# A change to a kernel

A Trainium2 kernel in Tile. Each change is traced through the code before it is run; then its result is given, and at the end why.

## The inputs

From the reference program:

~~~python
D_MODEL = 1024
BATCH = 1
SEQ = 512
DEPTH = 2
EPS = 1e-6
D_FF = -(-8 * D_MODEL // (3 * 256)) * 256
POOL_WINDOWS = (2, 4, 8, 16)
POOL_WIDTH = D_MODEL // 2
POOL_GROUP = POOL_WIDTH // len(POOL_WINDOWS)
HGRN_HEADS = 4
HGRN_DK = 128
HGRN_DV = (D_MODEL // 2) // HGRN_HEADS
HGRN_CHUNK = 64
HGRN_KW = HGRN_HEADS * HGRN_DK
HGRN_VW = HGRN_HEADS * HGRN_DV
HYB_IN = POOL_WIDTH + 2 * HGRN_KW + 2 * HGRN_VW
HYB_OUT = POOL_WIDTH + HGRN_VW
DIL_GROUPS = ((128, 1), (512, 4), (2048, 16))
ATT_HEADS_PER_GROUP = 8
ATT_HEAD_DIM = 64
ATT_GROUP_WIDTH = ATT_HEADS_PER_GROUP * ATT_HEAD_DIM
N_ATT_HEADS = len(DIL_GROUPS) * ATT_HEADS_PER_GROUP
ATT_QKV = 3 * len(DIL_GROUPS) * ATT_GROUP_WIDTH
ATT_OUT = ATT_GROUP_WIDTH
REL_BUCKETS = 32
REL_MAX_DIST = 2048
N_HYB = (DEPTH + 1) // 2
N_ATT = DEPTH // 2
kernel_name = 'hybrid_pool_hgrn2_dilated_attn_trunk'
_drawn_inputs = setup_inputs
def setup_inputs(seed: int = 0) -> dict:
    key = jax.random.key(seed)
    ks = jax.random.split(key, 17)
    def nrm(k, shape, scale):
        return jax.random.normal(k, shape, jnp.float32) * scale
    D = D_MODEL
    return {
        'x': nrm(ks[0], (BATCH, SEQ, D), 1.0),
        'c': nrm(ks[1], (BATCH, D), 1.0),
        'ada_w': nrm(ks[2], (DEPTH, 2, D, 3 * D), D ** -0.5),
        'ada_b': nrm(ks[3], (DEPTH, 2, 3 * D), 0.01),
        'norm_pre': 1.0 + nrm(ks[4], (DEPTH, 2, D), 0.1),
        'norm_post': 1.0 + nrm(ks[5], (DEPTH, 2, D), 0.1),
        'ffn_w_in': nrm(ks[6], (DEPTH, D, 2 * D_FF), D ** -0.5),
        'ffn_w_out': nrm(ks[7], (DEPTH, D_FF, D), D_FF ** -0.5),
        'hyb_w_in': nrm(ks[8], (N_HYB, D, HYB_IN), D ** -0.5),
        'hyb_w_out': nrm(ks[9], (N_HYB, HYB_OUT, D), HYB_OUT ** -0.5),
        'pool_w': nrm(ks[10], (N_HYB, len(POOL_WINDOWS), POOL_GROUP, POOL_GROUP), POOL_GROUP ** -0.5),
        'pool_scale': 1.0 + nrm(ks[11], (N_HYB, POOL_WIDTH), 0.1),
        'hgrn_lb_logits': nrm(ks[12], (N_HYB, HGRN_KW), 1.0),
        'hgrn_out_norm': 1.0 + nrm(ks[13], (N_HYB, HGRN_DV), 0.1),
        'att_w_qkv': nrm(ks[14], (N_ATT, D, ATT_QKV), D ** -0.5),
        'att_w_out': nrm(ks[15], (N_ATT, ATT_OUT, D), ATT_OUT ** -0.5),
        'rel_bias': nrm(ks[16], (REL_BUCKETS, N_ATT_HEADS), 0.5),
    }
def setup_inputs(seed=0):
    import zlib
    import numpy as np
    out = dict(_drawn_inputs(seed))
    spreads = {}
    factors = {}
    for name, (base, spread) in spreads.items():
        noise = np.random.default_rng([zlib.crc32(name.encode()), seed]).standard_normal(out[name].shape)
        drawn = base * np.exp(spread * noise) if base else spread * noise
        out[name] = __import__('jax').numpy.asarray(drawn.astype(out[name].dtype))
    for name, factor in factors.items():
        out[name] = (out[name] * factor).astype(out[name].dtype)
    return out
~~~

## The kernel

This version passes the check below. Parts that the changes do not touch are left out, as marked.

~~~python
import math
from contextlib import ExitStack
import numpy as np
import concourse.bacc as bacc
import concourse.bass as bass
import concourse.tile as tile
from concourse import mybir
from concourse._compat import with_exitstack
from concourse.bass_utils import run_bass_kernel_spmd
F32 = mybir.dt.float32
F32R = mybir.dt.float32r
I32 = mybir.dt.int32
AF = mybir.ActivationFunctionType
ALU = mybir.AluOpType
P = 128
D = 1024
ND = D // P
T = 512
HT = T // 2
D_FF = 2816
NF = D_FF // P
# ... lines 22 to 27 left out
MAX_DIST = 2048
MASKED = -1e30
KA = D + 1
LEVELS = (1, 2, 4, 8, 16)
W0 = 259
VEC0, VEC1 = 383, 255
UNIT = 512
F_UNITS = 24
T_UNITS = 8
# ... lines 37 to 45 stand in the diff
WARM = 13, 5, 7
HEAD = 8
N_EARLY = 2
PRE = 1
# ... lines 50 to 59 stand in the diff
        self.used[name] = [False] * units
        self.free_at[name] = [0] * units
    def drop(self, name):
        assert not any(self.used[name]), name
# ... lines 64 to 74 stand in the diff
                if any(used[s : s + units]):
                    continue
                whole = units == 1 and name != "t" and not used[min(s ^ 1, n - 1)]
                key = (whole, max(self.free_at[name][s : s + units]), name, s)
                if best is None or key < best:
                    best = key
        if best is None:
            return None
        *_, name, s = best
        for i in range(s, s + units):
            self.used[name][i] = True
        return (name, s, units)
    def get(self, units, only=None):
        r = self.alloc(units, only)
        assert r is not None, (units, self.free_units(), {n: "".join(".x"[u] for u in v) for n, v in self.used.items()})
        return r
    def free(self, r):
        self.clock += 1
        name, s, units = r
        for i in range(s, s + units):
            assert self.used[name][i]
            self.used[name][i] = False
            self.free_at[name][i] = self.clock
    def ap(self, r, n=None):
        name, s, units = r
        n = units * UNIT if n is None else n
        return self.tiles[name][:, s * UNIT : s * UNIT + n]
class Banks:
    def __init__(self, tiles):
        self.tiles = tiles
        self.order = list(range(len(tiles)))
    def get(self):
        assert self.order, "no bank"
        return self.order.pop(0)
    def free(self, b):
        assert b not in self.order
        self.order.append(b)
# ... lines 112 to 147 left out
def trunk(ctx: ExitStack, tc: tile.TileContext, a: dict, out: bass.AP, last: int = 3):
    nc = tc.nc
    pe, act, dve, pool, sp = nc.tensor, nc.scalar, nc.vector, nc.gpsimd, nc.sync
    sb = ctx.enter_context(tc.tile_pool(name="sb", bufs=1))
    adp = ctx.enter_context(tc.tile_pool(name="ad", bufs=3))
    psp = ctx.enter_context(tc.tile_pool(name="ps", bufs=1, space=bass.MemoryType.PSUM))
    drp = ctx.enter_context(tc.tile_pool(name="dr", bufs=1, space=bass.MemoryType.DRAM))
    ar, rr, tr = Arena(), Arena(), Arena()
    tr.add("t", sb.tile([P, T_UNITS * UNIT], F32, tag="t", name="t"), T_UNITS)
    ar.add("f", sb.tile([P, F_UNITS * UNIT], F32, tag="f", name="f"), F_UNITS)
    rr.add("r", sb.tile([P, R_UNITS * UNIT], F32R, tag="r", name="r"), R_UNITS)
    rr.add("o", sb.tile([P, O_UNITS * UNIT + 48], F32R, tag="o", name="o")[:, O_OFF : O_OFF + O_UNITS * UNIT], O_UNITS)
    ctx.enter_context(tc.tile_pool(name="far", bufs=1, side="right")).tile([P, 24], F32, tag="pad", name="pad")
    swings = [{"pool": None, "of": None, "units": u, "name": z, "side": side} for z, u, side in (("s", SWING, "left"), ("z", SWING2, "right"))]
    n_swing = [0]
    def swing_to(*arenas):
        change = [(z, arena) for z, arena in zip(swings, arenas) if z["of"] is not arena]
        for z, _ in change:
            if z["of"] is not None:
                for i in range(len(z["units"])):
                    z["of"].drop(f"{z['name']}{i}")
                z["pool"].__exit__(None, None, None)
            z["of"] = None
        for z, arena in change:
            if arena is None:
                continue
            n_swing[0] += 1
            z["of"], z["pool"] = arena, tc.tile_pool(name=f"swing{n_swing[0]}", bufs=1, side=z["side"], reuse_waits="tile")
# ... lines 176 to 182 stand in the diff
    ident = cst[:, 0:128]
    ones = cst[:, 128:129]
    mhalf = cst[:, 132:148]
    s1 = cst[:, 160:192].rearrange("p (s k) -> p s k", s=4)
    gp = cst[:, 192:224].rearrange("p (s k) -> p s k", s=4)
    mods = cst[:, 224:320].rearrange("p (s c) -> p s c", s=4)
    vecs = cst[:, 320:400]
    npre = vecs[:, 0:32].rearrange("p (s k) -> p s k", s=4)
    npost = vecs[:, 32:64].rearrange("p (s k) -> p s k", s=4)
# ... lines 192 to 204 left out
    newest, marks = [None], []
    held = [None]
    def hold(*engines):
        held[0] = tc.manual_schedule(engines={z.engine for z in engines})
        held[0].__enter__()
    def release():
        held[0].__exit__(None, None, None)
    SYNC = mybir.DependencyInfo(mybir.DependencyClass.Sync, mybir.DependencyReason.DATA)
    NOSYNC = mybir.DependencyInfo(mybir.DependencyClass.NoSync, mybir.DependencyReason.DATA)
    def mm(bank, o, lhsT, rhs, start, stop):
        i = pe.matmul(o, lhsT, rhs, start=start, stop=stop, skip_group_check=True)
        ins = i.ins
        newest[0] = ins.name
        if start:
            first_of[bank] = ins.name
        else:
            tc.add_manual_dep(ins, first_of[bank], NOSYNC, reason="the bank's flags")
        return i
    def after(d, lag=3):
        if len(marks) >= lag:
            tc.add_manual_dep(d.ins, marks[-lag], NOSYNC, reason="no sooner than it is of use")
    turn = [0]
    share = [0]
    def sub(o, x, y, by=0, eng=None):
        turn[0] += 1
        if eng is None:
            eng = pool if by and turn[0] % by == 0 else dve
        eng.tensor_tensor(o, x, y, ALU.subtract)
    blocks = []
    def plan(ap, n):
        base = len(blocks)
        for i in range(n):
            blocks.append(ap[i])
        return base
    w_qf = plan(a["w_qf"], 8)
# ... lines 240 to 243 left out
    w_fi = [0, 0]
    w_fo = [0, 0]
    w_fi[0] = plan(a["w_fi"][0], 2 * NF)
    w_fo[0] = plan(a["w_fo"][0], NF)
    w_qk = plan(a["w_aqk"][0:6], 6)
    w_av = plan(a["w_av"], 12)
    w_qk2 = plan(a["w_aqk"][6:24], 18)
    w_ao = plan(a["w_ao"], 4)
# ... lines 252 to 269 stand in the diff
        if i >= 12:
            after(d, 2)
        raw[i] = r
        state["load"] += 1
# ... lines 274 to 280 stand in the diff
        if state["load"] <= i and not load_next():
            return False
        only = zones(i)
        if only == "h" and "h" not in rr.tiles:
            return False
        r = rr.alloc(2, only)
        q = rr.alloc(2, only) if r is not None else None
        if q is None:
            if r is not None:
                rr.free(r)
            return False
        hi, lo, w = rr.ap(r), rr.ap(q), ar.ap(raw[i])
        act.activation(hi, w, AF.Copy)
        sub(lo, w, hi.bitcast(F32), share[0], by)
        ar.free(raw.pop(i))
        split[i] = (r, q, hi, lo)
        state["split"] += 1
        return True
    def zones(i):
        for base, n, to in fixed:
            if base <= i < base + n:
                return to
        return None
    busy = [False]
    def weights(i):
        while state["split"] <= i:
            assert split_next(), ("weights", i, ar.free_units(), rr.free_units())
        while not busy[0] and state["split"] <= min(i + ahead["split"], state["load"] - 1) and split_next(ahead["r"]):
            pass
        while state["load"] <= i + ahead["load"] and load_next(ahead["f"]):
            pass
        return split[i][2], split[i][3]
    def weights_done(i):
        marks.append(newest[0])
        r, q, _, _ = split.pop(i)
        rr.free(r)
        rr.free(q)
# ... lines 318 to 327 left out
    def ada_half(k):
        s, j = divmod(ada["at"], 12)
        i = 2 * ada["at"] + k
# ... lines 331 to 333 left out
        w = ada["loaded"].pop(i)
        ada["next"] = i + 1
        return dve.scalar_tensor_tensor(w, w, 1.0, sil, ALU.mult, ALU.mult, accum_out=mods[:, s, 2 * j + k : 2 * j + k + 1])
    def ada_step(until):
        if ada["at"] >= min(until, 48):
            return
        s, j = divmod(ada["at"], 12)
        for k in range(2):
            ada_half(k)
        if j == 7:
            sc = mods[:, s, 0:16].rearrange("p (k two) -> p k two", two=2)[:, :, 0]
            dve.scalar_tensor_tensor(s1[:, s, :], sc, 1.0, npre[:, s, :], ALU.add, ALU.mult)
        elif j == 11:
            dve.tensor_tensor(gp[:, s, :], mods[:, s, 16:24], npost[:, s, :], ALU.mult)
        ada["at"] += 1
    def scale_of(k):
        dve.scalar_tensor_tensor(s1[:, 0, k : k + 1], mods[:, 0, 2 * k : 2 * k + 1], 1.0, npre[:, 0, k : k + 1], ALU.add, ALU.mult)
    def shift(s, k):
        return mods[:, s, 2 * k + 1 : 2 * k + 2]
# ... lines 353 to 360 stand in the diff
    sp.dma_start(c_row, a["c"])
    for k in range(ND):
        sp.dma_start(xT[:, k, :], a["x"][k])
    sp.dma_start(vecs, a["vecs"])
    sp.dma_start(ident, a["ident"])
    ada_load(0)
    ada_load(1)
    load_next()
    ada_load(2)
    load_next()
# ... lines 371 to 374 left out
    act.activation(c_row, c_row, AF.Silu)
    c_banks = [bk.get() for _ in range(2)]
# ... lines 377 to 379 left out
    for _ in range(PREWARM):
        mm(c_banks[1], bk[c_banks[1]][:, 0:P], warm, warm, True, True)
    for i, b in enumerate(c_banks):
        mm(b, bk[b], small[0:1, 0:1].broadcast_to([1, P]), c_row[:, i * T : (i + 1) * T], True, True)
    def keep_warm(n, b=None, of=None):
        own = b is None
        b = bk.get() if own else b
        of = warm if of is None else of
        for _ in range(n):
# ... lines 389 to 423 left out
    tc.add_manual_dep(ada_half(1).ins, newest_rstd[0], SYNC, reason="they would slow each other down")
# ... lines 425 to 436 left out
    for k in range(ND):
# ... lines 438 to 440 left out
        hi, lo = weights(w_qf + k)
# ... lines 442 to 450 left out
        for _ in range(1 + k % 2):
# ... lines 452 to 469 left out
    def project(i, bank, halves=None, done=True):
        hi, lo = weights(i)
        cols = slice(0, T) if halves is None else slice(halves * HT, (halves + 1) * HT)
        o = bk[bank][:, cols]
        for k in range(ND):
            wh, wl = hi[:, k * P : (k + 1) * P], lo[:, k * P : (k + 1) * P]
            mm(bank, o, wh, h_hi[:, k, cols], k == 0, False)
            mm(bank, o, wh, h_lo[:, k, cols], False, False)
            mm(bank, o, wl, h_hi[:, k, cols], False, k == ND - 1)
        if done:
            weights_done(i)
    def split_into(hi, lo, src):
        act.activation(hi, src, AF.Copy)
        sub(lo, src, hi.bitcast(F32))
    def advance(chain):
        return next(chain, False)
# ... lines 486 to 490 left out
        for n, _ in enumerate(work):
# ... lines 492 to 498 left out
    def finish_half(s, hf, banks4):
        tok = slice(hf * HT, (hf + 1) * HT)
        b0 = banks4[0]
        u_rs = [tr.get(1) for _ in range(4)]
        us = [tr.ap(r).rearrange("p (k t) -> p k t", k=2) for r in u_rs]
# ... lines 504 to 534 left out
        for i in range(1, 4):
            for j in range(2):
                u, y, g = gained(i, j)
                act.activation(u, y, AF.Copy, scale=g)
            bk.free(banks4[i])
        yield True
        r = row_rstd(acc)
        yield True
        spread(b0, r, 2)
        def update(i):
            dve.tensor_tensor(us[i], us[i], rows, ALU.mult)
        def add(i):
            x = xT[:, pair(i), tok]
            (pool if i < 2 else dve).tensor_tensor(x, x, us[i], ALU.add)
            sq[i] = square(x)
        update(0)
        update(1)
        add(0)
        update(2)
        update(3)
        add(2)
        add(1)
        add(3)
        acc = total(sq, (2, 1))
        yield True
        for i in range(PRE, 4):
            for j in range(2):
                k = 2 * i + j
                act.activation(us[i][:, j, :], xT[:, k, tok], AF.Copy, scale=s1[:, s + 1, k : k + 1])
        yield True
# ... lines 565 to 570 stand in the diff
            for j in range(2):
# ... lines 572 to 583 stand in the diff
        for i in range(1, 4):
            scaled(i)
            shifted(i - 1)
            if i == 1:
                yield True
        bk.free(b0)
        shifted(3)
    def finish_last(s, hf, banks4):
        tok = slice(hf * HT, (hf + 1) * HT)
        u_rs = [tr.get(1) for _ in range(4)]
        us = [tr.ap(r).rearrange("p (k t) -> p k t", k=2) for r in u_rs]
        halves = lambda i: bk[banks4[i]].rearrange("p (k t) -> p k t", k=2)
        sq = [tr.get(1) for _ in range(4)]
# ... lines 597 to 601 left out
        def gained(i, j):
            return us[i][:, j, :], halves(i)[:, j, :], gp[:, s, 2 * i + j : 2 * i + j + 1]
        def on_dve(i, j):
            u, y, g = gained(i, j)
            dve.tensor_scalar(u, y, g, None, ALU.mult)
        on_dve(0, 0)
        for i in (1, 2):
            dve.tensor_tensor(sqs[0], sqs[0], sqs[i], ALU.add)
# ... lines 610 to 623 left out
        for n, z in enumerate((sqs[3][:, 0, :], sqs[3][:, 1, :], acc)):
            for c in range(2):
                mm(b0, o[:, c : c + 1], z[:, c * P : (c + 1) * P], ones, n == 0 and c == 0, n == 2)
        r = rstd(o[:, 0:2], D, 2)
        if hf:
            keep_warm(LAST_WARM[1], of=ident)
        yield True
        spread(b0, r, 2)
        rows = o[:, 0:HT].unsqueeze(1).broadcast_to([P, 2, HT])
        rb = sqs[0][:, 0, :]
        dve.tensor_tensor(us[0], us[0], rows, ALU.mult)
        act.activation(rb, o[:, 0:HT], AF.Copy)
        for i, eng in ((0, dve), (3, pool), (1, dve), (2, dve)):
            by = rb.unsqueeze(1).broadcast_to([P, 2, HT]) if eng is pool else rows
            if i:
                eng.tensor_tensor(us[i], us[i], by, ALU.mult)
            x = xT[:, 2 * i : 2 * i + 2, tok]
            eng.tensor_tensor(x, x, us[i], ALU.add)
            sp.dma_start(out[hf, i], x)
        for r in (*u_rs, *sq):
            tr.free(r)
        for b in {b0, *banks4}:
            bk.free(b)
    def out_project(s, base, n, srcs, ada_until, late=None):
        sets = [late[0], None] if late else [[bk.get() for _ in range(4)] for _ in range(2)]
        tail = ENDS[s][0]
        def operand(i, hf):
# ... lines 651 to 659 stand in the diff
            hi, lo = (rr.ap(r)[:, j * n : (j + 1) * n] for j in range(2))
            split_into(hi, lo, ar.ap(srcs[i])[:, cols])
            if hf != 0:
                ar.free(srcs[i])
            return r, hi, lo
        def step(i, halves, g):
            hi, lo = weights(base + i)
            ghi, glo = g
            for d in range(ND):
                wh, wl = hi[:, d * P : (d + 1) * P], lo[:, d * P : (d + 1) * P]
                for n_pass, (w, z) in enumerate(((wh, ghi), (wh, glo), (wl, ghi))):
                    for hf in halves:
                        bnk = sets[hf][d // 2]
                        c0 = (d % 2) * HT
                        t0 = hf * HT if z.shape[1] == T else 0
                        mm(
                            bnk,
                            bk[bnk][:, c0 : c0 + HT],
                            w,
                            z[:, t0 : t0 + HT],
                            i == 0 and n_pass == 0 and d % 2 == 0,
                            i == n - 1 and n_pass == 2,
                        )
                        yield
        ops = {}
        def rest(hf):
            for i in range(n - tail, n):
                for j in range(i, min(i + (AHEAD_OPS if hf else 1) + 1, n)):
                    if (hf, j) not in ops:
                        ops[hf, j] = operand(j, hf)
                g = ops.pop((hf, i))
                if hf == 0 and i == n - 1:
                    ops[1, n - tail] = operand(n - tail, 1)
                yield from step(i, (hf,), g[1:])
                if hf:
                    weights_done(base + i)
                if g[0]:
                    rr.free(g[0])
        finish = finish_last if s == last else finish_half
        if late:
            work = rest(0)
            for i in range(late[1]):
                for _ in range(3 * ND):
                    next(work)
                late[5](i)
            late[2]()
            hold(pe, act, dve, pool)
            for _ in work:
                pass
            late[3]()
            chain = finish(s, 0, sets[0])
            advance(chain)
            late[4]()
            sets[1] = [bk.get() for _ in range(4)]
# ... lines 714 to 727 stand in the diff
        interleave(rest(1), finish(s, 0, sets[0]), ENDS[s][1])
        chain = finish(s, 1, sets[1])
        if s == last:
            while advance(chain):
                pass
            release()
# ... lines 734 to 739 stand in the diff
            for first in range(0, n, 3):
                group = range(first, min(first + 3, n))
                hls = [weights(base + i) for i in group]
                for k in range(ND):
                    for i, (hi, lo) in zip(group, hls):
# ... lines 745 to 751 stand in the diff
                    for i in group:
                        weights_done(base + i)
                    if group[-1] == n - 1:
                        release()
                    done(banks, group[-1] + 1)
        banks_a = [bk.get() for _ in range(n // 2)]
        interleave(some(0), chain, ENDS[s - 1][2])
        for _ in some(1):
            pass
    qp_r, ks_r, f_r = ([ar.get(2, z) for _ in range(2)] for z in ("s", "s", "z"))
    T2 = 2 * T
    QP, KS, FT = ([ar.ap(x) for x in y] for y in (qp_r, ks_r, f_r))
    e, q1, lb, lb1 = (lbw[:, 4 * i : 4 * i + 4] for i in range(4))
    after(dve.tensor_tensor(e, lbl, lbl, ALU.subtract), 2)
    act.activation(e, e, AF.Exp)
    dve.reciprocal(q1, e)
    dve.tensor_tensor(e, e, q1, ALU.mult)
    dve.tensor_tensor(lb, e, e, ALU.subtract)
    dve.tensor_scalar(lb, lb, 0.0, None, ALU.max)
    dve.tensor_scalar(lb1, lb, -1.0, 1.0, ALU.mult, ALU.add)
    for h in range(4):
        act.activation(QP[h // 2][:, (h % 2) * T : (h % 2 + 1) * T], bk[banks8[h]], AF.Silu)
        bk.free(banks8[h])
    for h in range(4):
        b = banks8[4 + h]
        sl = slice((h % 2) * T, (h % 2 + 1) * T)
# ... lines 778 to 824 left out
    def biases():
        n_all = VEC0 + 2 * VEC1
        r0, r1, r2 = ar.get(2, "z"), ar.get(2, "z"), ar.get(1)
# ... lines 828 to 831 left out
        at = 0
# ... lines 833 to 848 left out
    ahead.update(load=4, split=2, f=0, r=0)
# ... lines 850 to 863 left out
    def values_block(kk):
        hi, lo = weights(w_v + kk)
        for k in (2 * kk, 2 * kk + 1):
            wh, wl = hi[:, (k % 2) * T : (k % 2 + 1) * T], lo[:, (k % 2) * T : (k % 2 + 1) * T]
# ... lines 868 to 875 left out
        for _ in range(2 - kk // 2):
# ... lines 877 to 889 left out
    U = ar.ap(u_r, 4 * U_w).rearrange("p (g t) -> p g t", g=4)
# ... lines 891 to 905 left out
    parts = [None] * 4
# ... lines 907 to 911 left out
    def means(g):
        cur, at = U[:, g, :], 0
        for i in range(g + 1):
# ... lines 915 to 917 left out
            cur, at = nxt, 1 - at
# ... lines 919 to 928 left out
        parts[g] = (d_r, dh_r, dl_r)
# ... lines 930 to 939 left out
        act.activation(dd, bk[b], AF.Copy, scale=pscale[:, g : g + 1])
# ... lines 941 to 1000 left out
    def outputs(h):
# ... lines 1002 to 1006 left out
        o_r = o_of[h] = tr.get(1)
        o = tr.ap(o_r)
        sums = col(4)
# ... lines 1010 to 1013 left out
        tiles = lambda z: z.rearrange("p (c v) -> p c v", c=4)
# ... lines 1015 to 1042 left out
    ahead.update(load=9, split=4, f=4)
# ... lines 1044 to 1060 left out
        for to, of in stores:
            after(sp.dma_start(to, of), 1)
        ar.free(vec_r)
    ahead.update(load=14, split=4, f=4, r=0)
# ... lines 1065 to 1074 left out
    def between(i):
# ... lines 1076 to 1078 left out
        elif i == 1:
            gated_head(1)
            states(3)
        elif i == 2:
# ... lines 1083 to 1086 left out
            swing_to(ar, rr)
        elif i == 4:
            gated_head(2)
            gated_head(3)
        if i < 4:
            ada_step(20)
        if i == 3:
            ada_step(20)
    def end_of_mixer():
        release()
        for r in (*qp_r, *ks_r, *A_r, v_r):
            ar.free(r)
        for r in (*t_regions, *g_rs0):
            tr.free(r)
        while ada["at"] < 20:
            ada_step(20)
        share[0] = 3
        swing_to(rr, rr)
# ... lines 1105 to 1117 stand in the diff
                dve.tensor_tensor(ar.ap(g)[:, cols], tr.ap(sa)[:, cols], b, ALU.mult)
            tr.free(sa)
            g_rs.append(g)
        def from_head(banks, n):
            while len(g_rs) < min(n // 2, N_EARLY):
                z = [x[len(g_rs)] for x in banks]
                gated([bk[b][:, 0:HT] for b in z], [bk[b][:, HT:T] for b in z])
                for b in z:
                    bk.free(b)
            if n == n_head:
# ... lines 1128 to 1137 stand in the diff
                for b in z:
# ... lines 1139 to 1150 stand in the diff
        chain = ffn(1, 0, 32, chain)
    N_QK = 6
    def attention(s, chain):
        ahead.update(load=N_QK, split=N_QK - 1, f=8, r=0)
        head_rs = []
        def keep_qk(i, r, y, half=None):
            o = ar.ap(r)
            if i == 1:
                o = o if half is None else o[:, half * HT : (half + 1) * HT]
            else:
                o = o.rearrange("p (r i) -> p r i", r=4)
                o = o if half is None else o[:, :, half * HT // 4 : (half + 1) * HT // 4]
                y = y.rearrange("p (i r) -> p r i", r=4)
            if i % 2 == 0:
                act.activation(o, y, AF.Copy, scale=0.125)
            else:
                dve.tensor_copy(o, y)
        def from_head(banks, n):
            if n == N_QK:
                rr.closed.discard("o")
                swing_to(ar, ar)
            for i in range(len(head_rs), N_QK if n == N_QK else 2):
                r = ar.get(1, "f" if i < 2 else "s")
                for hf in range(2):
                    keep_qk(i, r, bk[banks[hf][i // 2]][:, (i % 2) * HT : (i % 2 + 1) * HT], hf)
                head_rs.append(r)
# ... lines 1177 to 1181 left out
        ahead.update(load=5, split=3, f=8, r=0)
        biases_of = {}
        def load_biases(pair):
            r = ar.get(3) if pair else first_biases
            t = ar.ap(r, 2 * (W0 + 256)).rearrange("p (h n) -> p h n", h=2)
            for rows, cols, base, step, n, pitch, width in skewed:
                of = bass.AP(base.tensor, base.offset + 2 * pair * pitch, [[step, n], [pitch, 2], [1, width]])
# ... lines 1189 to 1193 left out
        PT = [ar.ap(r).rearrange("p (s r q) -> p s r q", s=4, r=4) for r in pt_rs]
# ... lines 1195 to 1199 left out
        def values(g):
            vb = [bk.get() for _ in range(4)]
            for kk in range(4):
                hi, lo = weights(w_av + 4 * g + kk)
                for k in (2 * kk, 2 * kk + 1):
                    wh, wl = hi[:, (k % 2) * T : (k % 2 + 1) * T], lo[:, (k % 2) * T : (k % 2 + 1) * T]
# ... lines 1206 to 1240 left out
        def scores(pair, r):
# ... lines 1242 to 1262 left out
            for hh in range(2):
# ... lines 1264 to 1266 left out
                base = bias_t[:, hh, 255 + r : 256 + r]
                bias = bass.AP(base.tensor, base.offset, [list(base.ap[0]), [W0 - r, 2], [-1, 256]])
# ... lines 1269 to 1295 left out
        def weighted(pair, b, first, end):
            todo = []
# ... lines 1298 to 1304 left out
            for n, (g, x, js) in enumerate(todo):
                for hh in range(2):
                    head = 2 * pair + hh
                    ps = halves_of[hh]
                    if js:
                        base = PT[hh][:, js[0] - x, 0, 32 * js[0] : 32 * js[0] + 1]
                        rhs = bass.AP(base.tensor, base.offset, [list(base.ap[0]), [4 * P + 32, len(js)], [P, 4], [1, 32]])
                        o = bk[b][ps, js[0] * P : (js[-1] + 1) * P].rearrange("p (j i r) -> p j r i", j=len(js), r=4)
                    else:
                        rhs = PT[hh][:, 1 + g, x, 32 * first : 32 * end]
                        o = bk[b][ps, :].rearrange("p (i r) -> p i r", r=4)[:, 32 * first : 32 * end, x]
                    lhsT = VV[g][:, x, head * 64 : head * 64 + 64]
                    mm(b if hh == 0 else (b, 1), o, lhsT, rhs, n == 0, n == len(todo) - 1)
        o_rs = []
        def output(pair):
# ... lines 1320 to 1322 left out
            act.activation(ar.ap(r), bk[b], AF.Copy)
            bk.free(b)
            o_rs.append(r)
        load_biases(0)
        hold(pe)
# ... lines 1328 to 1332 left out
                fill_in()
                transposed(r)
                if r < 2:
                    scores(pair, r + 2)
            fill_in(8 if pair == 0 else 1)
            output(pair)
            fill_in(5 if pair == 0 else 1)
        ahead.update(load=14, split=4, f=2, r=0)
# ... lines 1341 to 1357 stand in the diff
            if i < 2:
                scores(3, i + 2)
            else:
                transposed(3)
        def first_half():
            late_b[0] = bk.get()
            weighted(3, late_b[0], 0, 2)
            split_late(0)
            release()
        def second_half():
            late_b[0] = bk.get()
            weighted(3, late_b[0], 2, 4)
        def end_of_mixer():
# ... lines 1371 to 1373 left out
            swing_to(rr, rr)
            ahead.update(load=14, split=14, f=2, r=4)
        chain = out_project(s, w_ao, 4, (), 44, (out_banks, 3, first_half, second_half, end_of_mixer, between))
        rr.used["h"] = [False] * 2 * ND
        rr.drop("h")
# ... lines 1379 to 1470 left out
~~~

## The check

Each version is built for the chip and then run in the instruction-level simulator with its race detector on. The run must end, and the outputs must be finite and agree with the reference within bounds. A version can fail by a data race, a semaphore race, a deadlock, NaN or inf, wrong values, a read of memory that it has not written, or a refusal by the build. The simulator fills memory that was never written with NaN and refuses most reads of bytes that still belong to an earlier tile. Tile gives a tile its slot at its first write; tiles of one tag take their slots in the order in which the code first writes them, while other ready work may be reordered; a deadlock over slots is found when the kernel is built. The race detector takes semaphore waits and drains, with what follows from them, as order. Queue order serves between TensorE's matmuls and transposes, except in the row-tile case below; on another engine it does not order a compute instruction's write after an earlier compute instruction's read, whatever the distance. It also counts as data races, when nothing orders them, two engines on one PSUM bank and 32-partition quadrant, reads included; two matmuls from different row tiles of one tiling mode into one bank and quadrant; and two Pool instructions in which different Q7 cores both read or both write the same 16 partitions, the cores being counted from each operand's start partition. A wait on an engine's compute instruction covers its earlier compute instructions. Most reads of SBUF or PSUM bytes last written under another tensor's name are refused, padding included.

## Change 1, to the kernel above

~~~diff
--- before.py
+++ after.py
@@ -37,9 +37,8 @@
 R_UNITS = 14
 O_UNITS = 4
 O_OFF, H_OFF = 28, 8
-SWING = (4, 4, 4, 4)
+SWING = (8, 4, 4)
 SWING2 = (4, 4, 4)
-N_SWING2 = sum(SWING2)
 AHEAD_OPS = 3
 ENDS = ((8, ((29, ''), (40, ''), (85, ''), (107, ''), (121, ''), (131, 'p'), (131, '')), ((42, 'p'), (76, 'pd'), (116, 'd'), (143, ''), (166, ''), (177, 'p'), (197, 'd'))), (7, ((18, ''), (35, ''), (78, ''), (100, ''), (109, ''), (109, 'p'), (118, '')), ((35, ''), (41, 'pdd'), (78, ''), (119, ''), (124, ''), (124, ''), (124, 'd'))), (4, ((1, ''), (11, ''), (45, ''), (74, ''), (77, 'dp'), (77, 'p'), (77, '')), ((64, 'd'), (88, 'pd'), (88, 'd'), (155, ''), (169, ''), (171, ''), (175, ''))), (4, ((19, 'p'), (38, ''), (85, '')), ()))
 PREWARM = 4
@@ -50,10 +49,13 @@
 LAST_WARM = 3, 5
 ADA = 14, 15
 EARLY = 7
+N_PLAIN = 7
+AHEAD_SEVEN, LOAD_SEVEN, RESERVE_SEVEN = 3, 6, 6
+QUARTERS = ("r", "s1", "s2")
 class Arena:
     def __init__(self):
         self.clock = 0
-        self.closed = {"h"}
+        self.closed = {"h", "x"}
         self.tiles, self.used, self.free_at = {}, {}, {}
     def add(self, name, tile, units):
         self.tiles[name] = tile
@@ -64,11 +66,14 @@
         for d in (self.tiles, self.used, self.free_at):
             del d[name]
     def free_units(self, name=None):
-        return sum(not u for n, t in self.used.items() for u in t if (n not in self.closed if name is None else name == n))
+        return sum(not u for n, t in self.used.items() for u in t if (n not in self.closed if name is None else name in (n, n[0])))
     def alloc(self, units, only=None):
         best = None
         for name, used in self.used.items():
-            if name[0] not in only or (len(only) > 1 and name in self.closed) if only else name in self.closed:
+            if isinstance(only, tuple):
+                if name not in only:
+                    continue
+            elif name[0] not in only or (len(only) > 1 and name in self.closed) if only else name in self.closed:
                 continue
             n = len(used)
             for s in range(0, n - units + 1, 1 if units == 1 else 2):
@@ -176,7 +181,7 @@
             p = z["pool"].__enter__()
             for i, u in enumerate(z["units"]):
                 name = f"{z['name']}{i}"
-                t = p.tile([P, u * UNIT], F32 if arena is ar else F32R, tag=name, name=f"swing{n_swing[0]}_{i}")
+                t = p.tile([P, u * UNIT + 64 * (name == "s0")], F32 if arena is ar else F32R, tag=name, name=f"swing{n_swing[0]}_{i}")
                 arena.add(name, t, u)
     bk = Banks([psp.tile([P, 512], F32, tag=f"bank{i}", name=f"bank{i}") for i in range(8)])
     cst = sb.tile([P, 512], F32, tag="cst", name="cst")
@@ -252,18 +257,23 @@
     w_fi[1] = plan(a["w_fi"][1], 2 * NF)
     w_fo[1] = plan(a["w_fo"][1], NF)
     del blocks[(28, 28 + 66, 28 + 66 + 40, len(blocks))[last] :]
+    n_side = {s: NF - ENDS[s][0] - ND - N_EARLY for s in (1, 3)}
     fixed = [(w_qk, 6, "rso"), (w_av, w_ao - w_av, "ro"), (w_ao, 2, "h")]
     for i in range(2):
-        fixed.append((w_fi[i] + HEAD, 2 * NF - HEAD, "rs"))
-        fixed.append((w_fo[i], N_EARLY + N_SWING2, "rs"))
+        fixed.append((w_fi[i] + HEAD, 2 * NF - HEAD, QUARTERS))
+        fixed.append((w_fo[i], N_EARLY + n_side[2 * i + 1], "rs"))
     raw, split = {}, {}
     ahead = {"load": 0, "split": 0, "f": 0, "r": 0}
-    state = {"load": 0, "split": 0}
+    state = {"load": 0, "split": 0, "until": 1000, "z": False}
     def load_next(reserve=0):
         i = state["load"]
-        if i >= len(blocks) or ar.free_units("f") < reserve + 2:
+        if i >= len(blocks):
+            return False
+        if ar.free_units("f") + (state["z"] and zones(i) == QUARTERS) * ar.free_units("z") < reserve + 2:
             return False
         r = ar.alloc(2, "f")
+        if r is None and state["z"] and zones(i) == QUARTERS:
+            r = ar.alloc(2, "z")
         if r is None:
             return False
         d = sp.dma_start(ar.ap(r), blocks[i])
@@ -274,7 +284,7 @@
         return True
     def split_next(reserve=0, by=None):
         i = state["split"]
-        if i >= len(blocks):
+        if i >= min(len(blocks), state["until"]):
             return False
         if rr.free_units() + rr.free_units("h") * (zones(i) == "h") < reserve + 4:
             return False
@@ -353,8 +363,12 @@
     swing_to(ar, ar)
     x_r = ar.get(8, "f")
     xT = ar.ap(x_r).rearrange("p (k t) -> p k t", k=ND)
-    h_t = sb.tile([P, H_OFF + 2 * ND * T], F32R, tag="h", name="h")[:, H_OFF:]
-    h_hi, h_lo = (h_t[:, i * ND * T : (i + 1) * ND * T].rearrange("p (k t) -> p k t", k=ND) for i in range(2))
+    x_kept = [drp.tile([P, T], F32, tag=f"x{k}", name=f"x{k}") for k in range(ND)]
+    h_all = sb.tile([P, H_OFF + 64 + 2 * ND * T], F32R, tag="h", name="h")
+    h_ts = [h_all[:, H_OFF + off : H_OFF + off + 2 * ND * T] for off in (0, O_OFF)]
+    h_of = [[z[:, i * ND * T : (i + 1) * ND * T].rearrange("p (k t) -> p k t", k=ND) for i in range(2)] for z in h_ts]
+    h_hi, h_lo = h_of[0]
+    y_hi, y_lo = h_of[1]
     hold(pe, act, dve, sp)
     c_r = tr.get(2)
     c_row = tr.ap(c_r)[0:1, :]
@@ -565,6 +579,7 @@
         r = row_rstd(acc)
         yield True
         spread(b0, r, 2)
+        to_hi, to_lo = h_of[(s + 1) % 2]
         def scaled(i):
             if i >= PRE:
                 dve.tensor_tensor(us[i], us[i], rows, ALU.mult)
@@ -572,12 +587,12 @@
                 k = 2 * i + j
                 if i < PRE:
                     dve.scalar_tensor_tensor(us[i][:, j, :], xT[:, k, tok], s1[:, s + 1, k : k + 1], row, ALU.mult, ALU.mult)
-                act.activation(h_hi[:, k, tok], us[i][:, j, :], AF.Identity, bias=shift(s + 1, k))
+                act.activation(to_hi[:, k, tok], us[i][:, j, :], AF.Identity, bias=shift(s + 1, k))
         def shifted(i):
             for j in range(2):
                 k = 2 * i + j
                 dve.scalar_tensor_tensor(
-                    h_lo[:, k, tok], us[i][:, j, :], shift(s + 1, k), h_hi[:, k, tok].bitcast(F32), ALU.add, ALU.subtract
+                    to_lo[:, k, tok], us[i][:, j, :], shift(s + 1, k), to_hi[:, k, tok].bitcast(F32), ALU.add, ALU.subtract
                 )
             tr.free(u_rs[i])
         scaled(0)
@@ -651,9 +666,9 @@
             if late:
                 tok = slice(hf * HT, (hf + 1) * HT)
                 if not hf and i < len(srcs):
-                    split_into(h_hi[:, i, :], h_lo[:, i, :], ar.ap(srcs[i]))
+                    split_into(y_hi[:, i, :], y_lo[:, i, :], ar.ap(srcs[i]))
                     ar.free(srcs[i])
-                return None, h_hi[:, i, tok], h_lo[:, i, tok]
+                return None, y_hi[:, i, tok], y_lo[:, i, tok]
             cols = slice(0, T) if hf is None else slice(hf * HT, (hf + 1) * HT)
             n = cols.stop - cols.start
             r = rr.get(n // HT, "o")
@@ -714,14 +729,19 @@
             interleave(rest(1), chain, ENDS[s][1], True)
             return finish(s, 1, sets[1])
         for i in range(n - tail):
-            if i == N_EARLY + N_SWING2:
+            if i == N_EARLY + n_side[s]:
                 swing_to(rr, rr)
             g = operand(i, None)
+            if srcs[i][0] == "x":
+                k = srcs[i][1]
+                sp.dma_start(xT[:, k, :], x_kept[k])
             for _ in step(i, (0, 1), g[1:]):
                 pass
-            ada_step(ada_until)
+            if i % 4 != 3:
+                ada_step(ada_until)
             weights_done(base + i)
             rr.free(g[0])
+        ar.drop("x")
         hold(pe, act, dve, pool)
         for _ in rest(0):
             pass
@@ -734,6 +754,7 @@
         return chain
     def project_head(s, base, n, chain, done):
         banks = []
+        x_hi, x_lo = h_of[s % 2]
         def some(hf):
             banks.append([bk.get() for _ in range(n // 2)] if hf else banks_a)
             cols = slice(hf * HT, (hf + 1) * HT)
@@ -745,7 +766,7 @@
                         b = banks[hf][i // 2]
                         wh, wl = hi[:, k * P : (k + 1) * P], lo[:, k * P : (k + 1) * P]
                         o = bk[b][:, (i % 2) * HT : (i % 2 + 1) * HT]
-                        for n_pass, (w, z) in enumerate(((wh, h_hi), (wh, h_lo), (wl, h_hi))):
+                        for n_pass, (w, z) in enumerate(((wh, x_hi), (wh, x_lo), (wl, x_hi))):
                             mm(b, o, w, z[:, k, cols], k == 0 and n_pass == 0 and i % 2 == 0, k == ND - 1 and n_pass == 2)
                             yield
                 if hf:
@@ -1105,13 +1126,188 @@
         ahead.update(load=14, split=14, f=2, r=4)
     none = lambda: None
     chain = out_project(0, w_ho, 8, mix_r, 20, (out_banks, EARLY, end_of_mixer, none, none, between))
+    def project_halves(i, bank):
+        hi, lo = weights(i)
+        for k in range(ND):
+            wh, wl = hi[:, k * P : (k + 1) * P], lo[:, k * P : (k + 1) * P]
+            for n_pass, (w, z) in enumerate(((wh, y_hi), (wh, y_lo), (wl, y_hi))):
+                for hf in range(2):
+                    cols = slice(hf * HT, (hf + 1) * HT)
+                    mm(bank, bk[bank][:, cols], w, z[:, k, cols], k == 0 and n_pass == 0 and hf == 0, k == ND - 1 and n_pass == 2)
+        weights_done(i)
+    Q = ND // 2
+    by_chunk = lambda z: z.rearrange("p (k t) -> p k t", k=Q)
+    def quarter(z, i, j):
+        return z[:, i * Q : (i + 1) * Q, j * HT : (j + 1) * HT]
+    def sums_of_h():
+        o_r, s_r = rr.get(4, "o"), rr.get(8, ("s0",))
+        own = rr.tiles["s0"][:, O_OFF : O_OFF + 8 * UNIT]
+        place = {1: rr.ap(o_r), 2: own[:, 0 : 4 * UNIT], 3: own[:, 4 * UNIT :]}
+        to = {t: [by_chunk(z[:, i * 2 * UNIT : (i + 1) * 2 * UNIT]) for i in range(2)] for t, z in place.items()}
+        to[4] = [quarter(z, 0, 1) for z in (y_hi, y_lo)]
+        def whole(i, j):
+            r = tr.get(2)
+            z = by_chunk(tr.ap(r))
+            dve.tensor_tensor(z, *(quarter(x, i, j).bitcast(F32) for x in (y_hi, y_lo)), ALU.add)
+            return r, z
+        def parts(t, z):
+            act.activation(to[t][0], z, AF.Copy)
+            sub(to[t][1], z, to[t][0].bitcast(F32), 0, dve)
+        (r1, t1), (r2, h12) = whole(0, 0), whole(0, 1)
+        dve.tensor_tensor(t1, t1, h12, ALU.subtract)
+        parts(1, t1)
+        yield
+        r3, h22 = whole(1, 1)
+        dve.tensor_tensor(h12, h22, h12, ALU.subtract)
+        parts(3, h12)
+        tr.free(r2)
+        yield
+        dve.scalar_tensor_tensor(t1, h22, -1.0, t1, ALU.mult, ALU.subtract)
+        tr.free(r3)
+        parts(2, t1)
+        r4, h21 = whole(1, 0)
+        dve.scalar_tensor_tensor(t1, t1, -1.0, h21, ALU.mult, ALU.subtract)
+        tr.free(r4)
+        yield
+        parts(4, t1)
+        tr.free(r1)
+        yield (o_r, s_r), to
+    def sevens(base, fs, sums_r, new_gated, g_rs):
+        held_r, t = sums_r
+        h = {n: [quarter(z, i, j) for z in (y_hi, y_lo)] for n, (i, j) in (("h11", (0, 0)), ("h21", (1, 0)), ("h22", (1, 1)))}
+        of = {
+            1: ("a1", h["h11"], "x"), 6: ("s2", t[2], "x"), 7: ("s3", t[3], "x"), 4: ("b2", t[4], "x"),
+            2: ("a2", h["h21"], "y"), 5: ("s1", t[1], "z"), 3: ("s4", h["h22"], "z"),
+        }
+        made = (("a", 0, 4), ("s12", 3, 4), ("s3", 6, 4), ("s4", 11, 2))
+        todo = sorted((7 * n + at, f, what, u) for n, f in enumerate(fs) for what, at, u in made)
+        ops, fsum, bank, reg = {}, {}, {}, {}
+        f_last = fs[-1]
+        def quarters(f, i):
+            z = ar.ap(raw[base + 2 * f + i])
+            return z, z[:, 0:T], z[:, T : 2 * T]
+        def make_next():
+            _, f, what, u = todo[0]
+            while state["load"] <= base + 2 * f + 1:
+                if not load_next(2):
+                    return False
+            if rr.free_units("r") + rr.free_units("s1") + rr.free_units("s2") < u:
+                return False
+            if ar.free_units("z") < 2 * (what == "s12"):
+                return False
+            a, a1, a2 = quarters(f, 0)
+            if what != "s4":
+                b, b1, b2 = quarters(f, 1)
+            if what == "a":
+                src = a
+            elif what == "s12":
+                fsum[f] = ar.get(2, "z")
+                src = ar.ap(fsum[f])
+                dve.tensor_tensor(src[:, 0:T], b1, b2, ALU.add)
+                dve.tensor_tensor(src[:, T : 2 * T], src[:, 0:T], a1, ALU.add)
+            elif what == "s3":
+                src = b
+                dve.tensor_tensor(b1, a1, b1, ALU.add)
+            else:
+                src = ar.ap(fsum[f])[:, 0:T]
+                dve.tensor_tensor(src, ar.ap(fsum[f])[:, T : 2 * T], a2, ALU.add)
+            rs = [rr.get(2, QUARTERS) for _ in range(u // 2)]
+            if u == 4:
+                hi, lo = (rr.ap(r) for r in rs)
+            else:
+                hi, lo = rr.ap(rs[0])[:, 0:T], rr.ap(rs[0])[:, T : 2 * T]
+            act.activation(hi, src, AF.Copy)
+            sub(lo, src, hi.bitcast(F32), 0, dve)
+            if what == "a":
+                ops[f, "a1"], ops[f, "a2"] = ((None, hi[:, 0:T], lo[:, 0:T]), (rs, hi[:, T:], lo[:, T:]))
+            elif what == "s12":
+                ops[f, "s2"], ops[f, "s1"] = ((None, hi[:, T:], lo[:, T:]), (rs, hi[:, 0:T], lo[:, 0:T]))
+            elif what == "s3":
+                ops[f, "s3"], ops[f, "b2"] = ((None, hi[:, 0:T], lo[:, 0:T]), (rs, hi[:, T:], lo[:, T:]))
+                ar.free(raw.pop(base + 2 * f + 1))
+            else:
+                ops[f, what] = (rs, hi, lo)
+                ar.free(fsum.pop(f))
+                ar.free(raw.pop(base + 2 * f))
+            todo.pop(0)
+            return True
+        def product(f, m):
+            while (f, of[m][0]) not in ops:
+                assert make_next(), (f, m, todo[0], ar.used, rr.used, state)
+            for _ in range(AHEAD_SEVEN):
+                if not todo or not make_next():
+                    break
+            while state["load"] < base + 2 * f + LOAD_SEVEN and load_next(RESERVE_SEVEN):
+                pass
+            w, z, to = of[m]
+            rs, hi, lo = ops.pop((f, w))
+            to, cols = to == "x", slice(HT * (to == "z"), HT * (to == "z") + HT)
+            first = (f, to) not in bank
+            if first:
+                bank[f, to] = bk.get()
+            b = bank[f, to]
+            for k in range(Q):
+                ks = slice(k * P, (k + 1) * P)
+                for n_pass, (w, v) in enumerate(((hi, z[0]), (hi, z[1]), (lo, z[0]))):
+                    mm(b, bk[b][:, cols], w[:, ks], v[:, k, :], first and k == 0 and n_pass == 0, k == Q - 1 and n_pass == 2)
+            for r in rs or ():
+                rr.free(r)
+            marks.append(newest[0])
+        def behind(f, m):
+            x, y = (bk[bank[f, i]] if (f, i) in bank else None for i in (True, False))
+            if m == 1:
+                reg[f, 1] = tr.get(1)
+            elif m == 7:
+                reg[f, 2] = tr.get(1)
+            yz, u3 = (tr.ap(reg[f, i]) if (f, i) in reg else None for i in (1, 2))
+            if m == 1:
+                act.activation(yz[:, 0:HT], x[:, 0:HT], AF.Copy)
+            elif m == 6:
+                act.activation(yz[:, HT:T], x[:, 0:HT], AF.Copy)
+            elif m == 7:
+                act.activation(u3[:, 0:HT], x[:, 0:HT], AF.Copy)
+            if {(f, 7), (f, 5)} <= done and m in (7, 5):
+                dve.tensor_tensor(u3[:, 0:HT], y[:, HT:T], u3[:, 0:HT], ALU.add)
+            if m == 3:
+                dve.tensor_tensor(yz, y, yz, ALU.add)
+                act.activation(yz, yz, AF.Silu)
+                bk.free(bank.pop((f, False)))
+            if {(f, 3), (f, 4)} <= done:
+                g_rs.append(new_gated())
+                g = ar.ap(g_rs[-1])
+                dve.scalar_tensor_tensor(g[:, HT:T], u3[:, 0:HT], -1.0, yz[:, HT:T], ALU.mult, ALU.mult)
+                dve.scalar_tensor_tensor(g[:, 0:HT], x[:, 0:HT], -1.0, yz[:, 0:HT], ALU.mult, ALU.mult)
+                bk.free(bank.pop((f, True)))
+                for i in (1, 2):
+                    tr.free(reg.pop((f, i)))
+        done = set()
+        seq = []
+        for n, f in enumerate(fs):
+            p = f - 1
+            if n == 0:
+                seq += [(f, 1), (f, 2), (f, 6), (f, 5), (f, 7)]
+            elif f < f_last:
+                seq += [(f, 1), (f, 2), (p, 4), (f, 6), (p, 3), (f, 5), (f, 7)]
+            else:
+                seq += [(f, 1), (p, 4), (f, 6), (p, 3), (f, 7), (f, 5), (f, 2), (f, 4), (f, 3)]
+        hold(pe)
+        for f, m in seq:
+            product(f, m)
+            done.add((f, m))
+            behind(f, m)
+        release()
+        for r in held_r:
+            rr.free(r)
     def ffn(s, layer, ada_until, chain):
         base = w_fi[layer]
         n_head = HEAD
         ahead.update(load=n_head, split=n_head - 1, f=4, r=0)
         g_rs = []
+        def new_gated():
+            n = len(g_rs) - N_EARLY
+            return ar.get(1, "f" if n < 0 or n >= n_side[s] + ND else "z" if n < n_side[s] else "x")
         def gated(ab, bb):
-            sa, g = tr.get(1), ar.get(1, "z" if N_EARLY <= len(g_rs) < N_EARLY + N_SWING2 else "f")
+            sa, g = tr.get(1), new_gated()
             for cols, a, b in zip(((0, T),) if len(ab) == 1 else ((0, HT), (HT, T)), ab, bb):
                 cols = slice(*cols)
                 act.activation(tr.ap(sa)[:, cols], a, AF.Silu)
@@ -1128,10 +1324,16 @@
                 head_banks.extend(banks)
         head_banks = []
         project_head(s, base, n_head, chain, from_head)
+        for k in range(ND):
+            sp.dma_start(x_kept[k], xT[:, k, :])
+        ar.add("x", ar.ap(x_r), ND)
         rr.closed.add("o")
         swing_to(rr, ar)
-        ahead.update(load=6, split=4, f=4, r=0)
-        for f in range(N_EARLY, NF):
+        ahead.update(load=6, split=4, f=RESERVE_SEVEN, r=0)
+        state["until"] = base + 2 * N_PLAIN
+        state["z"] = True
+        sums = sums_of_h()
+        for f in range(N_EARLY, N_PLAIN):
             if f < n_head // 2:
                 z = [x[f] for x in head_banks]
                 gated([bk[b][:, 0:HT] for b in z], [bk[b][:, HT:T] for b in z])
@@ -1139,12 +1341,16 @@
                     bk.free(b)
                 continue
             ba, bb = bk.get(), bk.get()
-            project(base + 2 * f, ba)
-            project(base + 2 * f + 1, bb)
-            ada_step(ada_until)
+            project_halves(base + 2 * f, ba)
+            advance(sums)
+            project_halves(base + 2 * f + 1, bb)
             gated([bk[ba]], [bk[bb]])
             bk.free(ba)
             bk.free(bb)
+        sums_r = list(sums)[-1]
+        sevens(base, range(N_PLAIN, NF), sums_r, new_gated, g_rs)
+        state["until"], state["z"] = 1000, False
+        state["split"] = base + 2 * NF
         ahead.update(load=14, split=14, f=2, r=4)
         return out_project(s, w_fo[layer], NF, g_rs, ada_until)
     if last >= 1:
@@ -1341,17 +1547,17 @@
         scores(3, 0)
         scores(3, 1)
         out_banks = [bk.get() for _ in range(4)]
-        rr.add("h", h_t, 2 * ND)
+        rr.add("h", h_ts[1], 2 * ND)
         rr.used["h"] = [k % ND < 4 for k in range(2 * ND)]
         for _ in range(2):
             split_next(0, pool)
         for i, r in enumerate(o_rs):
-            split_into(h_hi[:, i, :], h_lo[:, i, :], ar.ap(r))
+            split_into(y_hi[:, i, :], y_lo[:, i, :], ar.ap(r))
             ar.free(r)
         late_b = [None]
         def split_late(hf):
             tok = slice(hf * HT, (hf + 1) * HT)
-            split_into(h_hi[:, 3, tok], h_lo[:, 3, tok], bk[late_b[0]][:, tok])
+            split_into(y_hi[:, 3, tok], y_lo[:, 3, tok], bk[late_b[0]][:, tok])
             bk.free(late_b[0])
         def between(i):
             transposed(i)
~~~

### Trace

1. The hunks, in order.
   - Constants: `SWING` becomes (8, 4, 4), still 16 units. `N_PLAIN`, `QUARTERS` and others are new. "x" is closed in arenas.
   - `free_units` and `alloc` accept a first letter or a tuple.
   - Swing tile `s0` gains 64 columns.
   - `fixed` uses `QUARTERS` and `n_side`. `load_next` may use "z". `split_next` obeys `until`.
   - DRAM tiles `x0..x7`. The h tile becomes `h_all` with two views 28 elements apart.
   - `finish_half`, `out_project` and `project_head` choose a view. `out_project` reloads xT, skips `ada_step` at i % 4 == 3 and drops "x".
   - New `project_halves`, `sums_of_h` and `sevens`. `ffn` and the attention tail are adapted.

2. Algebra of `sums_of_h`. h11 is k 0-3, tokens 0-255; h12 is k 0-3, tokens 256-511; h21 and h22 are k 4-7. The lines give T1 = h11-h12, T3 = h22-h12, T2 = -h22-T1 = h12-h11-h22, and T4 = -T2-h21 = h11+h22-h12-h21. The weights are S1 = b1+b2, S2 = S1+a1, S3 = a1+b1, S4 = S2+a2.

3. Products: P1 = a1 h11, P2 = a2 h21, P3 = S4 h22, P4 = b2 T4, P5 = S1 T1, P6 = S2 T2, P7 = S3 T3.
   - P1+P2 is gate half 0.
   - P1+P6+P5+P3 has a1 terms h12 and a2 terms h22, and every b term cancels: gate half 1.
   - P1+P6+P7+P5 has b1 terms -h12 and b2 terms -h22. P1+P6+P7+P4 has -h11 and -h21.
   
   Both last sums are negated by the -1.0 in `scalar_tensor_tensor`. The signs agree.

4. Are the partial sums read at the right moment? First f=7: 1, 2, 6, 5, 7. `yz[:, 0:HT]` copies x after P1, `yz[:, HT:T]` after P6, `u3` after P7. Then y's right half, holding P5 alone, is added. Middle f=8: 1, 2, (7,4), 6, (7,3), 5, 7; P3 lands after u3 used P5. Last f=21: 1, 6, 7, 5, 2, 4, 3; at m=7 the set lacks 5, so the add happens at m=5. All are right.

5. PSUM flags. Bank x starts at P1, and later products carry start False on set bits, so they add. Bank y starts with P2 on columns 0:256; P5 on 256:512 finds clear bits and overwrites, and P3 adds. For f=21 P5 starts and P2 overwrites. The Trainium skill's PSUM page says `first_mm` clears the whole bank's bits and later writes go by the bit, which fits. On the chip `last_mm` has no effect, and `mm` passes `skip_group_check=True`, so continuing after `stop` is harmless here. Two f's open use 4 banks of 8. Copies by ScalarE between matmuls of one bank are serialized by tile dependencies.

6. Does T4 overwrite h12 while plain projections still need it? `advance(sums)` runs once for f=4, 5, 6, ending at the third yield. `parts(4, t1)` runs in `list(sums)[-1]`, after the last `project_halves`. h12 was already summed in the first step. It closes.

7. Scratch for sums: `tr` holds r1 and r2 (4 units), then r3 makes 6, plus one `sa`, within 8. `s0` is requested whole: split blocks past the head are limited to r, s1, s2, and head blocks are done, so it is free. Its slice 28 to 28+4096 fits 4160 columns. "o" is closed and empty, and is returned by `held_r` before `operand` asks for it.

8. Weight operands. Order per f: a at 0, s12 at 3, s3 at 6, s4 at 11. S1 reads b1 before s3 overwrites it; a2's raw survives until s4; S2 sits in `fsum`'s right half until then. The register freed with a2, s1 and b2 is never popped before its partner: 1 before 2, 6 before 5, 7 before 4 in every sequence.

9. Gate slots. `n_side` is 22-7-8-2 = 5 for s=1 and 22-4-8-2 = 8 for s=3. Gates 2..6 (or 2..9) go to z, the next eight to x, the last 7 (or 4) to f. Loop range(15) (or range(18)) consumes all x ones, so `ar.drop("x")` holds. z is emptied before i = 7 (or 10), where `swing_to(rr, rr)` drops it.

10. Space inside f and z. f has 24-8-2 = 14 units left. For f=18 in s=1 gates hold 2 of these; raws up to block f=20 number about five after s3 frees b, 10 units, leaving room. For f=19, 3 gates plus 10 leaves one unit, enough for the gate. z has 12: 5 gates, fsum 2 to 4, at most a raw pair. In s=3 z has 8 gates and 4 left for two fsums; raws mostly fit f. These are tight and depend on exact make order, so an allocator assertion remains a residual risk.

11. xT. The stores to `x_kept` follow `project_head`, after the chain has updated x. New gates write the same "f" bytes, ordered after the DMA reads. Reload of unit k comes after `operand` read `srcs[i]`, and `srcs[i][1]` is k. All eight units are reloaded before `finish`. DRAM tiles are pool tiles, so the store-to-load order is tracked.

12. Views. finish s=0 writes `h_of[1]`, read by `project_head(1)`; s=1 writes `h_of[0]` for attention; s=2 writes `h_of[1]`. Late operands use y in the same view that `finish_half` writes, so halves stay disjoint. `rr.add("h", h_ts[1], ...)` matches. Whether an omitted part of the first mixer places an operand in `h_hi` directly cannot be seen; `mix_r` is passed as sources.

13. Modulations. s=1 needs 12 steps from 20 to 32; i = 0..14 without 3, 7, 11 gives exactly 12. s=3 needs 4 and has 14. Both arrive before `finish`.

14. SBUF growth is 256 bytes in h and 256 in `s0`; the total includes omitted tiles. New DVE operands have at most one PSUM tensor each and begin at partition 0. No GpSimd operand touches PSUM.

15. Forecast: the algebra, flags, lifetimes and reload close. The riskiest access is T4 over h12 in `y_hi`, closed by the third `yield` before `parts(4, t1)`. Residual doubt lies in arena tightness and SBUF size. A pass is expected.

Verdict before the run: it passes the check (chance of passing: 77 in 100).

### Result

The version passed the check. It also gave the right result on a Trainium2 chip.

## Why change 1 passed

A near version was refused by the build:

~~~text
ValueError: I-3021 (InstTensorTensor): ins[0], tensor 'bank4_78', is in PSUM, which the Pool engine (nc.gpsimd) cannot read or write, and the compiler refuses it. Issue this instruction on nc.vector or nc.scalar, or give it a tensor in SBUF
  line 1362, in trunk: chain = ffn(1, 0, 32, chain)
  line 1356, in ffn: sevens(base, range(N_PLAIN, NF), sums_r, new_gated, g_rs)
  line 1303, in sevens: behind(f, m)
  line 1266, in behind: summing.tensor_tensor(part(1, 0), o("y"), part(1, 0), ALU.add)
~~~

From that version to this one (the hunks that bear on the fault; 12 others are left out):

~~~diff
--- before.py
+++ after.py
@@ -232,5 +231,4 @@
     turn = [0]
     share = [0]
-    summing = pool
     def sub(o, x, y, by=0, eng=None):
         turn[0] += 1
@@ -1248,43 +1250,35 @@
                 ks = slice(k * P, (k + 1) * P)
                 for n_pass, (w, v) in enumerate(((hi, z[0]), (hi, z[1]), (lo, z[0]))):
-                    mm(b, bk[b][:, 0:HT], w[:, ks], v[:, k, :], first and k == 0 and n_pass == 0, k == Q - 1 and n_pass == 2)
+                    mm(b, bk[b][:, cols], w[:, ks], v[:, k, :], first and k == 0 and n_pass == 0, k == Q - 1 and n_pass == 2)
             for r in rs or ():
                 rr.free(r)
             marks.append(newest[0])
         def behind(f, m):
-            o = lambda z: bk[bank[f, z]][:, 0:HT]
-            part = lambda n, i: tr.ap(reg[f, n])[:, i * HT : (i + 1) * HT]
+            x, y = (bk[bank[f, i]] if (f, i) in bank else None for i in (True, False))
             if m == 1:
                 reg[f, 1] = tr.get(1)
-                act.activation(part(1, 0), o("x"), AF.Copy)
-            elif m == 6:
-                act.activation(part(1, 1), o("x"), AF.Copy)
             elif m == 7:
                 reg[f, 2] = tr.get(1)
-                act.activation(part(2, 0), o("x"), AF.Copy)
-            elif m == 2:
-                summing.tensor_tensor(part(1, 0), o("y"), part(1, 0), ALU.add)
-                bk.free(bank.pop((f, "y")))
-                act.activation(part(1, 0), part(1, 0), AF.Silu)
+            yz, u3 = (tr.ap(reg[f, i]) if (f, i) in reg else None for i in (1, 2))
+            if m == 1:
+                act.activation(yz[:, 0:HT], x[:, 0:HT], AF.Copy)
+            elif m == 6:
+                act.activation(yz[:, HT:T], x[:, 0:HT], AF.Copy)
+            elif m == 7:
+                act.activation(u3[:, 0:HT], x[:, 0:HT], AF.Copy)
             if {(f, 7), (f, 5)} <= done and m in (7, 5):
-                summing.tensor_tensor(part(2, 0), o("z"), part(2, 0), ALU.add)
+                dve.tensor_tensor(u3[:, 0:HT], y[:, HT:T], u3[:, 0:HT], ALU.add)
             if m == 3:
-                summing.tensor_tensor(part(1, 1), o("z"), part(1, 1), ALU.add)
-                bk.free(bank.pop((f, "z")))
-                act.activation(part(1, 1), part(1, 1), AF.Silu)
-                g = g_of(f)
-                dve.scalar_tensor_tensor(g[:, HT:T], part(2, 0), -1.0, part(1, 1), ALU.mult, ALU.mult)
-            if m == 4:
-                g = g_of(f)
-                dve.scalar_tensor_tensor(g[:, 0:HT], o("x"), -1.0, part(1, 0), ALU.mult, ALU.mult)
-                bk.free(bank.pop((f, "x")))
+                dve.tensor_tensor(yz, y, yz, ALU.add)
+                act.activation(yz, yz, AF.Silu)
+                bk.free(bank.pop((f, False)))
             if {(f, 3), (f, 4)} <= done:
-                tr.free(reg.pop((f, 1)))
-                tr.free(reg.pop((f, 2)))
-        def g_of(f):
-            if ("g", f) not in reg:
-                reg["g", f] = new_gated()
-                g_rs.append(reg["g", f])
-            return ar.ap(reg["g", f])
+                g_rs.append(new_gated())
+                g = ar.ap(g_rs[-1])
+                dve.scalar_tensor_tensor(g[:, HT:T], u3[:, 0:HT], -1.0, yz[:, HT:T], ALU.mult, ALU.mult)
+                dve.scalar_tensor_tensor(g[:, 0:HT], x[:, 0:HT], -1.0, yz[:, 0:HT], ALU.mult, ALU.mult)
+                bk.free(bank.pop((f, True)))
+                for i in (1, 2):
+                    tr.free(reg.pop((f, i)))
         done = set()
         seq = []
~~~

The easiest place to break was the arithmetic after each product in `behind`, where a partial sum still lies in PSUM. The near version set `summing = pool` and issued `summing.tensor_tensor(part(1, 0), o("y"), part(1, 0), ALU.add)`, with `o` reading `bk[bank[f, z]]`. The build refused it: `ins[0]`, tensor `bank4_78`, "is in PSUM, which the Pool engine (nc.gpsimd) cannot read or write". The deciding rule is in the message, and the Trainium skill's PSUM page says the same of GpSimd.

This version removes `summing`. Its sums are `dve.tensor_tensor(u3[:, 0:HT], y[:, HT:T], u3[:, 0:HT], ALU.add)` and `dve.tensor_tensor(yz, y, yz, ALU.add)`, each with one PSUM input. The copies out of PSUM are on `act`. The new splits in `parts` and `make_next` pass `dve` to `sub`.

The values also hold. P1+P6+P5+P3 leaves a1·h12 + a2·h22, and the two negated sums are turned back by `-1.0`. `first = (f, to) not in bank` gives one start per bank, so P5 on the other columns overwrites where the bits are clear, or P2 does so in the last block. T4 overwrites h12 only after the third `yield`, when the last `project_halves` is already issued. The near version was refused before simulation, so its run shows nothing about these points.

The trace in hindsight. None of it was false. Step 14 decided the point that the near version failed on: at most one PSUM tensor per new DVE operand set, and none for GpSimd. Steps 3 to 6 carry the values: recounted, the seven products give the four wanted sums, and `advance(sums)` runs for f = 4, 5 and 6, which reaches the third `yield`. Step 9's 5 and 8 side gates and step 13's 12 and 14 `ada_step` calls also recount. Step 10 rested on estimates ("about five", "mostly fit"). Steps 12 and 14 left an omitted first-mixer part and the SBUF total open. The pass settles those doubts for this build: no `get` assertion, no lack of space, no wrong view.

To carry over. When a kernel moves sums that read matmul banks onto another engine, check each operand's memory first: GpSimd may not touch PSUM, while VectorE may take one PSUM tensor. When one bank then serves two column ranges, and one is still to be added to when the other begins, check that only its first matmul has start set.
